# A change to a kernel

A Trainium2 kernel in Tile for eight cores. Each change is traced through the code before it is run; then its result is given, and at the end why.

## The inputs

From the reference program:

~~~python
D_MODEL = 1024
BATCH = 1
SEQ = 512
DEPTH = 2
GRID_W = 64
CTX_LEN = 256
N_MIXERS = 2
NORM_EPS = 1e-6
ATTN_HEADS = 16
ATTN_KV_HEADS = 4
HEAD_DIM = D_MODEL // ATTN_HEADS
ATTN_GROUP = ATTN_HEADS // ATTN_KV_HEADS
Q_WIDTH = ATTN_HEADS * HEAD_DIM
KV_WIDTH = ATTN_KV_HEADS * HEAD_DIM
QKV_WIDTH = Q_WIDTH + 2 * KV_WIDTH
AXIS_DIM = HEAD_DIM // 2
ROPE_THETA = 10000.0
Q_BLOCK = 128
HGRN_WIDTH = D_MODEL
HGRN_EXPAND = 128
HGRN_HEADS = HGRN_WIDTH // HGRN_EXPAND
HGRN_DK = HGRN_EXPAND
HGRN_DV = HGRN_WIDTH // HGRN_HEADS
HGRN_CHUNK = 64
FFN_HIDDEN = ((8 * D_MODEL // 3 + 255) // 256) * 256
N_ATTN_LAYERS = (DEPTH + 1) // 2
N_HGRN_LAYERS = DEPTH // 2
kernel_name = 'hybrid_gqa_hgrn2_adaln_prefix_dit'
_drawn_inputs = setup_float32
def setup_float32(seed: int = 0) -> dict:
    key = jax.random.key(0)
    ks = jax.random.split(key, 19)
    D = D_MODEL
    def nrm(k, shape, scale):
        return jax.random.normal(k, shape, jnp.float32) * scale
    return {
        'x': nrm(ks[0], (BATCH, SEQ, D), 1.0),
        'c': nrm(ks[1], (BATCH, D), 1.0),
        'ctx': nrm(ks[2], (BATCH, CTX_LEN, D), 1.0),
        'c_ctx': nrm(ks[3], (D,), 1.0),
        'ada_w': nrm(ks[4], (DEPTH, D, 6 * D), 0.5 * D ** -0.5),
        'ada_b': nrm(ks[5], (DEPTH, 6 * D), 0.02),
        'norm_mix_w': 1.0 + nrm(ks[6], (DEPTH, D), 0.05),
        'norm_ffn_w': 1.0 + nrm(ks[7], (DEPTH, D), 0.05),
        'attn_w_qkv': nrm(ks[8], (N_ATTN_LAYERS, D, QKV_WIDTH), D ** -0.5),
        'attn_q_norm': 1.0 + nrm(ks[9], (N_ATTN_LAYERS, HEAD_DIM), 0.05),
        'attn_k_norm': 1.0 + nrm(ks[10], (N_ATTN_LAYERS, HEAD_DIM), 0.05),
        'attn_w_o': nrm(ks[11], (N_ATTN_LAYERS, Q_WIDTH, D), Q_WIDTH ** -0.5),
        'hgrn_w_in': nrm(ks[12], (N_HGRN_LAYERS, D, 5 * HGRN_WIDTH), D ** -0.5),
        'hgrn_lb_logits': nrm(ks[13], (DEPTH, HGRN_WIDTH), 0.5),
        'hgrn_out_norm': 1.0 + nrm(ks[14], (N_HGRN_LAYERS, HGRN_WIDTH), 0.05),
        'hgrn_w_o': nrm(ks[15], (N_HGRN_LAYERS, HGRN_WIDTH, D), HGRN_WIDTH ** -0.5),
        'ffn_w_in': nrm(ks[16], (DEPTH, D, 2 * FFN_HIDDEN), D ** -0.5),
        'ffn_w_out': nrm(ks[17], (DEPTH, FFN_HIDDEN, D), FFN_HIDDEN ** -0.5),
        'final_norm_w': 1.0 + nrm(ks[18], (D,), 0.05),
    }
def setup_float32(seed=0):
    import zlib
    import numpy as np
    out = dict(_drawn_inputs(seed))
    spreads = {}
    factors = {'ctx': 3.822,
     'norm_mix_w': 3.68,
     'attn_q_norm': 8.0,
     'attn_k_norm': 8.0,
     'hgrn_out_norm': 7.002,
     'norm_ffn_w': 3.188}
    for name, (base, spread) in spreads.items():
        noise = np.random.default_rng([zlib.crc32(name.encode()), seed]).standard_normal(out[name].shape)
        drawn = base * np.exp(spread * noise) if base else spread * noise
        out[name] = __import__('jax').numpy.asarray(drawn.astype(out[name].dtype))
    for name, factor in factors.items():
        out[name] = (out[name] * factor).astype(out[name].dtype)
    return out
def setup_inputs():
    return {k: jnp.asarray(v).astype(jnp.bfloat16) for k, v in setup_float32(0).items()}
~~~

## The kernel

This version passes the check below. Parts that the changes do not touch are left out, as marked.

~~~python
import ml_dtypes
import numpy as np
import concourse.bass as bass
from concourse import mybir
BF = mybir.dt.bfloat16
F32 = mybir.dt.float32
FR = mybir.dt.float32r
U16 = mybir.dt.uint16
AF = mybir.ActivationFunctionType
OP = mybir.AluOpType
AX = mybir.AxisListType
G8 = [list(range(8))]
# ... lines 13 to 35 left out
def kernel(tc, ins, outs):
    nc = tc.nc
    V, A, P, T, S = nc.vector, nc.scalar, nc.gpsimd, nc.tensor, nc.sync
    out = outs[0]
    D = 1024
# ... lines 41 to 48 left out
    import contextlib
    es = contextlib.ExitStack()
    with es:
        W = es.enter_context(tc.sbuf_pool(name="w", bufs=1))
        K = es.enter_context(tc.sbuf_pool(name="k", bufs=1))
        X = es.enter_context(tc.sbuf_pool(name="x", bufs=2))
        PS = es.enter_context(tc.psum_pool(name="ps", bufs=4))
        PB = es.enter_context(tc.psum_pool(name="pb", bufs=2))
        def wt(shape, dt=BF, name=None, tag=None):
            return W.tile(shape, dt, name=name, tag=tag or name)
        def psb(name="mm"):
            return PS.tile([128, 512], F32, tag="mm", name=name)
        mod_all = [wt([128, 8, 12], F32, f"mod_all{l}") for l in range(2)]
        o0_all = [wt([128, 8, 256], BF, f"o0_all{p}") for p in range(3)]
        h1_all = [wt([128, 8, 260], BF, f"h1_all{p}") for p in range(3)]
# ... lines 64 to 69 stand in the diff
        sem_iter = iter(cc.sems)
        def gather(dst, src):
            sem = next(sem_iter)
            n = cc.remote_dma_broadcast_einops(dst[:], src, remote_sem=sem, repeat="R p f -> S p R f")
            cc.wait_inc(sem, n, acquire=[dst[:]])
        def alltoall(dst, src):
# ... lines 76 to 81 stand in the diff
        A.activation(epsd[:], epsd[:], AF.Exp)
        vrow1 = wt([16, 128], BF, "vrow1")
        A.dma_start(out=vrow1[0:8, :], in_=ins["c"][0, :].rearrange("(c p) -> c p", p=128))
        A.dma_start(out=vrow1[8:16, :], in_=ins["c_ctx"][:].rearrange("(c p) -> c p", p=128))
        identb = wt([128, 128], BF, "identb")
# ... lines 87 to 95 left out
        A.dma_start(out=vrow[32:44, :], in_=ins["ada_b"][:, :].rearrange("l (c p) -> (l c) p", p=128))
        P.dma_start(out=vrow[0:16, :], in_=ins["norm_mix_w"][:, :].rearrange("l (c p) -> (l c) p", p=128))
        P.dma_start(out=vrow[16:32, :], in_=ins["norm_ffn_w"][:, :].rearrange("l (c p) -> (l c) p", p=128))
        A.dma_start(out=vrow[44:52, :], in_=ins["hgrn_out_norm"][0, :].rearrange("(c p) -> c p", p=128))
        P.dma_start(out=vrow[52:60, :], in_=ins["final_norm_w"][:].rearrange("(c p) -> c p", p=128))
        P.dma_start(out=vrow[60:62, :], in_=ins["hgrn_lb_logits"][:, :])
        NV = 62
        xt = []
        mine0 = []
        def load_x(i):
            t = X.tile([128, D], BF, tag="t2k", bufs=7, name=f"x{i}")
# ... lines 107 to 113 left out
        wqkv = X.tile([128, 8, 256], BF, tag="send", name="wqkv")
# ... lines 115 to 122 left out
        A.dma_start(out=const[:], in_=const_d[:, :])
        identf = const[:, 0:128]
        rope = const[:, 128:512].rearrange("p (s i a c) -> p s i a c", s=3, i=4, a=2)
        qkw = wt([128, 2, 64], BF, "qkw")
        P.dma_start(out=qkw[:, 0, :], in_=ins["attn_q_norm"][0:1, :].partition_broadcast(128))
        P.dma_start(out=qkw[:, 1, :], in_=ins["attn_k_norm"][0:1, :].partition_broadcast(128))
        identr = wt([128, 128], FR, "identr")
# ... lines 130 to 132 left out
        def warm(n):
            ps = psb("ps_warm")
            for _ in range(n):
                T.matmul(ps[:], identb[:], wz[:], start=True, stop=True)
        wo0 = wt([128, 8, 128], BF, "wo0")
        hwi = wt([128, 8, 5, 128], BF, "hwi")
        wo1 = wt([128, 8, 128], BF, "wo1")
        fwi = [wt([128, 8, 2, 352], BF, "fwi0")]
        fwo = [wt([128, 3, D], BF, f"fwo{l}") for l in range(2)]
# ... lines 142 to 152 left out
        def load_group1():
            hold(wo0[0:1, 0, 0:1], mod_all[0][0:1, 0, 0:1])
            S.dma_start(out=wo0[:], in_=ins["attn_w_o"][0].rearrange("(c p) n -> p c n", p=128))
            load_ffn(0)
# ... lines 157 to 169 left out
        def rsq(dst, src, n):
            V.tensor_scalar(src, src, 1.0 / n, EPS, OP.mult, OP.add)
            P.tensor_tensor(dst, src, mhalf[:, 0:dst.shape[1]], OP.pow)
        pt = PS.tile([128, 96], BF, tag="mm", name="pt_c")
# ... lines 174 to 185 left out
        pv = PS.tile([128, 96], BF, tag="mm", name="pt_v")
        T.transpose(pv[:, 0:NV], vrow[0:NV, :], identb[0:NV, 0:NV])
# ... lines 188 to 192 left out
        onorm = vec[:, 44:52]
        fnorm = vec[:, 52:60]
        lbl = vec[:, 60:62]
        mods = []
        def mod_stage(l):
            ps = psb("ps_mod")
            for k in range(8):
                for j in range(6):
                    T.matmul(ps[:, 4 * j:4 * j + 4], adaw[l][:, k, j * 128:(j + 1) * 128],
                             sc[:, k].rearrange("p x l -> p (x l)"), start=k == 0 and j == 0, stop=k == 7, skip_group_check=True)
            mine = wt([128, 6, 2], F32, f"mod_mine{l}")
            psv = ps[:, 0:24].rearrange("p (j x l) -> p j x l", x=2, l=2)
            V.tensor_tensor(mine[:], psv[:, :, 0, :], adab[l].unsqueeze(2).to_broadcast([128, 6, 2]), OP.add)
# ... lines 206 to 224 stand in the diff
            g = wt([128, 2], F32, name)
            V.tensor_copy(g[:], src[:, bass.ds(vpid, 1), :].rearrange("p o l -> p (o l)"))
            return g
        def own_gate(l, at, name, f=1.0):
# ... lines 229 to 238 stand in the diff
        def transpose_x(p):
            for h in range(2):
                ps = PS.tile([128, 4, 256], BF, tag="mm", name="ps_xT")
                for c in range(4):
# ... lines 243 to 304 stand in the diff
        def qkv_mm(p):
            ps = psb("ps_qkv")
            n = 1 if p == 0 else 0
            for i in range(2):
                for k in range(8):
# ... lines 310 to 351 stand in the diff
                T.transpose(pq[:, 1, i, :], qk[:, i, 2:4, :].rearrange("p h d -> p (h d)"), identr[:])
            A.copy(qT[:, 256 * p:256 * p + 256], pq[:, 0].rearrange("p i n -> p (i n)").bitcast(F32))
            A.copy(kT[:, 256 * p:256 * p + 256], pq[:, 1].rearrange("p i n -> p (i n)").bitcast(F32))
        def attn_scores(i, h):
            ns = 2 if i < 2 else 6
            sl = slice(64 * h, 64 * h + 64)
            sc_ = PB.tile([128, 1024], F32, tag="sc", name="ps_sc")
            n = ns * 128
            for lo in range(0, n, 512):
                hi = min(n, lo + 512)
                T.matmul(sc_[:, lo:hi], qT[sl, i * 128:(i + 1) * 128], kT[sl, lo:hi], start=True, stop=True)
            st = X.tile([128, 4], F32, tag="ast", bufs=4, name="ast")
            V.tensor_reduce(st[:, 0:1], sc_[:, 0:n], AX.X, OP.max)
            V.tensor_scalar(st[:, 1:2], st[:, 0:1], -0.125, None, OP.mult)
            pr = X.tile([128, 768], BF, tag="t2k", bufs=7, name="prob")
# ... lines 367 to 401 stand in the diff
            V.tensor_copy(pay[:, 256:258], ps[:, 0:2])
            V.tensor_tensor(pay[:, 258:260], ps[:, 0:2], pay[:, 256:258], OP.subtract)
            gather(dst, pay[:])
        def proj_residual(src, wo, h, gate, n):
            ps = psb("ps_y")
            for k in range(8):
                T.matmul(ps[:, 0:n], wo[:, k, :], src(k), start=k == 0, stop=k == 7)
            V.scalar_tensor_tensor(h, ps[:, 0:n], gate, h, OP.mult, OP.add)
        def rstd_tok(hall):
            ss = X.tile([128, 2], F32, tag="rss", name="rss")
            V.tensor_reduce(ss[:], hall[:, :, 256:260].rearrange("p r (x i) -> p i r x", i=2), AX.XY, OP.add)
            rt = X.tile([128, 2], FR, tag="rst", bufs=6, name="rst")
            rsq(rt[:], ss[:], D)
            return rt
        def rstd_bcast(rt):
            ps = psb("ps_rb")
            for i in range(2):
                T.matmul(ps[:, i * 128:(i + 1) * 128], rt[:, i:i + 1].to_broadcast([128, 128]), identr[:], start=True, stop=True)
            rb = X.tile([128, 256], F32, tag="rb", name="rb")
            A.copy(rb[:], ps[:, 0:256])
            return rb
        HT = ((0, 128), (1, 128), (2, 96))
        def ffn_bias(l):
            shb = wt([128, 8, 2], BF, f"shb2_{l}")
            V.tensor_copy(shb[:], mods[l]["sh2"])
            ps = psb("ps_fb")
            for ht, m in HT:
                for au in range(2):
                    o = (ht * 2 + au) * 2
                    for k in range(8):
                        T.matmul(ps[0:m, o:o + 2], fwi[l][:, k, au, ht * 128:ht * 128 + m], shb[:, k, :], start=k == 0, stop=k == 7)
            fb = wt([128, 3, 2, 2], F32, f"fb{l}")
            V.tensor_copy(fb[:, 0:2].rearrange("p t a n -> p (t a n)"), ps[:, 0:8])
            V.tensor_copy(fb[0:96, 2].rearrange("p a n -> p (a n)"), ps[0:96, 8:12])
            fbh = wt([128, 3, 2], F32, f"fbh{l}")
# ... lines 437 to 480 stand in the diff
                T.matmul(ps[:, 0:256], identb[:], r[:, k, :], start=k == 0, stop=k == 7)
            V.scalar_tensor_tensor(h, ps[:, 0:256], gate, h, OP.mult, OP.add)
        def dump(n, ap):
            if DBG:
                DBG(nc, nc.sync, n, ap)
        def hp(p):
# ... lines 487 to 546 stand in the diff
        for j in range(4):
            for k in range(8):
                T.matmul(ps[:, 2 * j:2 * j + 2], hwi[:, k, j, :], shb1[:, k, :], start=k == 0, stop=k == 7)
        hb = wt([128, 4, 2], F32, "hb")
# ... lines 551 to 566 stand in the diff
        A.activation(lb[:, 0:1], lb[:, 0:1], AF.Exp)
        V.tensor_scalar(lb[:, 0:1], lb[:, 0:1], 1.0, None, OP.add)
        V.reciprocal(lb[:, 1:2], lb[:, 0:1])
        V.tensor_scalar(lb[:, 2:3], lb[:, 1:2], -1.0, 1.0, OP.mult, OP.add)
        V.tensor_scalar(lb[:, 2:3], lb[:, 2:3], 0.5, None, OP.mult)
        V.tensor_scalar(lb[:, 3:4], lb[:, 1:2], LB_FLOOR, lb[:, 2:3], OP.max, OP.add)
# ... lines 573 to 578 left out
        qgv = wt([128, 1792], BF, "qgv", tag="qkvh")
        qh, gh = qgv[:, 0:512], qgv[:, 512:1024]
        vh = qgv[:, 1024:1792].rearrange("p (j n) -> p j n", j=6)
        def hin(p):
# ... lines 583 to 593 stand in the diff
            V.tensor_tensor(tz[:], ps[:].rearrange("p (a t) -> p a t", a=2), rb2, OP.mult)
# ... lines 595 to 606 stand in the diff
                    for k in range(8):
                        T.matmul(ps[:, d * 256:(d + 1) * 256], hwi[:, k, d, :], hn[:, k, 0:256], start=k == 0, stop=k == 7)
                tq = X.tile([128, 2, 256], F32, tag="t2k", bufs=7, name="tq")
                V.tensor_tensor(tq[:], ps[:].rearrange("p (a t) -> p a t", a=2), rb2, OP.mult)
# ... lines 611 to 622 stand in the diff
        cx = cls[:, 1288:1548]
        for t in (cl[0], cl[1], cx):
            P.memset(t[:, 0:1], 0.0)
        def scan(dst, g, n):
            V.tensor_tensor_scan(dst, onesb[:, 0:1].to_broadcast([128, n]), g, 0.0, OP.mult, OP.add)
# ... lines 628 to 631 left out
        def refs(d, start, step, n):
            base = (256 if d == 0 else 0) + start
            return cl[d][:, base:base + (n - 1) * step + 1:step]
        npad = 0
        pads = {}
        for d in range(2):
            for B in (64, 32, 16):
                for r in ("q", "k"):
                    pads[d, B, r] = pad12[:, npad]
# ... lines 641 to 650 left out
        for d in range(2):
# ... lines 652 to 672 left out
                dd = X.tile([128, 512], F32, tag="t2k", bufs=7, name="dd")
# ... lines 674 to 693 left out
            dd = X.tile([128, 512], F32, tag="t2k", bufs=7, name="dd")
# ... lines 695 to 711 left out
            for j in range(4):
# ... lines 713 to 722 left out
                if (j % 2 == 0) == (d == 0):
                    o_ = j + 1 if d == 0 else j - 1
                    T.matmul(ps[:, o_ * 128:(o_ + 1) * 128], big[128][1][:, c], big[128][0][:, o_ * 128:(o_ + 1) * 128],
                             start=True, stop=True, skip_group_check=True)
                    lo, hi = min(lo, o_ * 128), max(hi, (o_ + 1) * 128)
                if (j < 2) == (d == 0):
                    t0 = 256 if d == 0 else 0
                    T.matmul(ps[:, t0:t0 + 256], big[256][1][:, c], big[256][0][:, t0:t0 + 256],
                             start=True, stop=True, skip_group_check=True)
                    lo, hi = min(lo, t0), max(hi, t0 + 256)
                (A.copy if j % 2 else V.tensor_copy)(arest[d][:, 2 + j, lo:hi], ps[:, lo:hi])
                av(vl(j), arest[d][:, 2 + j, lo:hi], lo, hi)
        oq = X.tile([128, 512], BF, tag="h1k", bufs=10, name="oq")
        A.activation(oq[:], po[:, 0:512], AF.Square)
        ps = psb("ps_oss")
        for j in range(4):
            T.matmul(ps[:, j:j + 1], oq[:, j * 128:(j + 1) * 128], onesb[:, 0:1], start=True, stop=True)
        oss = wt([128, 4], F32, "oss")
        ort = wt([128, 4], FR, "ort")
        V.tensor_scalar(oss[:], ps[:, 0:4], 4.0 / 128.0, 4.0 * EPS, OP.mult, OP.add)
        P.tensor_tensor(ort[:], oss[:], mhalf[:, 0:4], OP.pow)
        ps = psb("ps_orb")
        for j in range(4):
            T.matmul(ps[:, j * 128:(j + 1) * 128], ort[:, j:j + 1].to_broadcast([128, 128]), identr[:], start=True, stop=True)
        orr = X.tile([128, 512], F32, tag="t2k", bufs=7, name="orr")
        V.scalar_tensor_tensor(orr[:], gh, 1.0, ps[:], OP.add, OP.mult)
        opay = X.tile([128, 512], BF, tag="h1k", bufs=10, name="opay1")
# ... lines 750 to 772 stand in the diff
                for c in range(8):
                    T.transpose(ps[:, c, :], fin_all[p][:, c, i * 128:(i + 1) * 128], identb[:])
                ot = X.tile([128, D], BF, tag="t2k", bufs=7, name="ot")
                if i:
                    A.activation(ot[:], ps[:].rearrange("p c n -> p (c n)"), AF.Copy, scale=rt[:, i:i + 1].bitcast(F32))
                else:
# ... lines 779 to 781 stand in the diff
~~~

## The check

Each version is built for the chip and then run in the instruction-level simulator with its race detector on. The run must end, and the outputs must be finite and agree with the reference within bounds. A version can fail by a data race, a semaphore race, a deadlock, NaN or inf, wrong values, a read of memory that it has not written, or a refusal by the build. The simulator fills memory that was never written with NaN and refuses most reads of bytes that still belong to an earlier tile. Tile gives a tile its slot at its first write; tiles of one tag take their slots in the order in which the code first writes them, while other ready work may be reordered; a deadlock over slots is found when the kernel is built.

## Change 1, to the kernel above

~~~diff
--- before.py
+++ after.py
@@ -64,6 +64,7 @@
         r0 = [wt([128, 8, 256], BF, f"r0_{p}") for p in range(3)]
         h2_all, h3_all, fin_all, r1, o1_all = h1_all, h1_all, h1_all, r0, o0_all
         every = mod_all + o0_all + h1_all + r0
+        order = contextlib.ExitStack()
         cc = es.enter_context(
             tc.collective(replica_groups=G8, shared_outs=[t[:] for t in every], sems=26)
         )
@@ -76,6 +77,7 @@
             sem = next(sem_iter)
             n = cc.remote_dma_broadcast_einops(dst[:], src, remote_sem=sem, rearrange="R p S f -> S p R f")
             cc.wait_inc(sem, n, acquire=[dst[:]])
+        order.enter_context(tc.manual_schedule())
         pid = S.partition_id()
         epsd = wt([128, 1], F32, "epsd")
         V.memset(epsd[:], 0.0)
@@ -206,19 +208,19 @@
             V.tensor_tensor(mine[:], mine[:], psv[:, :, 1, :], OP.add)
             if l == 0:
                 mine0.append(mine)
-                P.tensor_copy(wqkv[0:1, 0, 128:129], mine[0:1, 0, 0:1])
+                V.tensor_copy(wqkv[0:1, 0, 128:129], mine[0:1, 0, 0:1])
                 load_wq(128, (pid // 2) * 64 + 1024, 64)
                 load_wq(192, (pid // 2) * 64 + 1280, 64)
                 for i in range(3, 6):
                     load_x(i)
             gather(mod_all[l], mine[:].rearrange("p j l -> p (j l)"))
+        def mod_use(l):
             m = mod_all[l][:].rearrange("p r (j l) -> p (r j) l", l=2)
             s1 = wt([128, 8, 2], F32, f"s1_{l}")
             s2 = wt([128, 8, 2], F32, f"s2_{l}")
             for dst, at, w in ((s1, 8, nmix[l]), (s2, 32, nffn[l])):
                 V.scalar_tensor_tensor(dst[:], m[:, at:at + 8, :], 1.0, w.unsqueeze(2).to_broadcast([128, 8, 2]), OP.add, OP.mult)
             mods.append(dict(s1=s1, s2=s2, sh1=m[:, 0:8, :], sh2=m[:, 24:32, :], m=m))
-        mod_stage(0)
         vpid = V.partition_id()
         ppid = P.partition_id()
         def own(src, name):
@@ -229,10 +231,6 @@
             g = wt([128, 2], F32, name)
             V.tensor_scalar(g[:], mods[l]["m"][:, bass.ds(vpid + at, 1), :].rearrange("p o l -> p (o l)"), f, None, OP.mult)
             return g
-        g1 = [own_gate(0, 16, "g1_0")]
-        g2 = [own_gate(0, 40, "g2_0", 0.5)]
-        s2o = [own(mods[0]["s2"], "s2o_0")]
-        load_group1()
         xT = wt([128, 8, 768], FR, "xT", tag="big2")
         ssx = wt([128, 6], F32, "ssx")
         rsx = wt([128, 6], F32, "rsx")
@@ -243,62 +241,56 @@
                     for i in range(2):
                         T.transpose(ps[:, c, i * 128:(i + 1) * 128], xt[2 * p + i][:, (4 * h + c) * 128:(4 * h + c + 1) * 128], identb[:])
                 (V.tensor_copy if h else A.copy)(xT[:, 4 * h:4 * h + 4, 256 * p:256 * p + 256], ps[:])
-        def sum_x(i, after=None):
+        def sum_x(i):
             junk = X.tile([128, D], BF, tag="junk", bufs=1, name="junk")
-            if after is not None:
-                V.tensor_copy(junk[0:1, 0:1], after.bitcast(F32))
-            if i < 5:
-                A.activation(junk[:], xt[i][:], AF.Square, accum_out=ssx[:, i:i + 1])
-            else:
-                V.scalar_tensor_tensor(junk[:], xt[i][:], 1.0, xt[i][:], OP.mult, OP.mult, accum_out=ssx[:, i:i + 1])
+            A.activation(junk[:], xt[i][:], AF.Square, accum_out=ssx[:, i:i + 1])
+        csw = wt([128, 2, 6, 2, 64], F32, "csw", tag="big3")
+        cw, sw = csw[:, 0], csw[:, 1]
+        def rope_weights():
+            for h in range(2):
+                w = qkw[:, h, :]
+                V.tensor_copy(cw[:, 0:2, h, :], w.unsqueeze(1).to_broadcast([128, 2, 64]))
+                wv = w.rearrange("p (a b c) -> p a b c", a=2, b=2)
+                for b in range(2):
+                    cv = cw[:, 2:6, h, :].rearrange("p i (a b c) -> p i a b c", a=2, b=2)[:, :, :, b, :]
+                    sv = sw[:, 2:6, h, :].rearrange("p i (a b c) -> p i a b c", a=2, b=2)[:, :, :, b, :]
+                    V.tensor_tensor(cv, rope[:, 0], wv[:, :, b, :].unsqueeze(1).to_broadcast([128, 4, 2, 16]), OP.mult)
+                    V.tensor_tensor(sv, rope[:, 1 + b], wv[:, :, 1 - b, :].unsqueeze(1).to_broadcast([128, 4, 2, 16]), OP.mult)
+        wr = [wt([128, 8, 256], FR, "wqkr0", tag="qkvh"), wt([128, 8, 256], FR, "wqkr1", tag="fwi1")]
+        def scale_w(n):
+            for c in range(8):
+                if c % 3 == 1:
+                    A.activation(wr[n][:, c, :], wqkv[:, c, :], AF.Copy, scale=mods[0]["s1"][:, c, n:n + 1])
+                else:
+                    V.tensor_scalar(wr[n][:, c, :], wqkv[:, c, :], mods[0]["s1"][:, c, n:n + 1], None, OP.mult)
+        mod_stage(0)
         transpose_x(0)
+        rope_weights()
         for i in range(3):
             sum_x(i)
         rsq(rsx[:, 0:2], ssx[:, 0:2], D)
-        csw = wt([128, 2, 6, 2, 64], F32, "csw", tag="big3")
-        cw, sw = csw[:, 0], csw[:, 1]
-        V.tensor_copy(cw[0:1, 0, 0, 0:1], mine0[0][0:1, 0, 0:1])
-        for h in range(2):
-            w = qkw[:, h, :]
-            V.tensor_copy(cw[:, 0:2, h, :], w.unsqueeze(1).to_broadcast([128, 2, 64]))
-            wv = w.rearrange("p (a b c) -> p a b c", a=2, b=2)
-            for b in range(2):
-                cv = cw[:, 2:6, h, :].rearrange("p i (a b c) -> p i a b c", a=2, b=2)[:, :, :, b, :]
-                sv = sw[:, 2:6, h, :].rearrange("p i (a b c) -> p i a b c", a=2, b=2)[:, :, :, b, :]
-                V.tensor_tensor(cv, rope[:, 0], wv[:, :, b, :].unsqueeze(1).to_broadcast([128, 4, 2, 16]), OP.mult)
-                V.tensor_tensor(sv, rope[:, 1 + b], wv[:, :, 1 - b, :].unsqueeze(1).to_broadcast([128, 4, 2, 16]), OP.mult)
-        warm(6)
-        transpose_x(1)
-        transpose_x(2)
-        warm(4)
+        warm(8)
+        mod_use(0)
         m0 = mods[0]
-        wr = [wt([128, 8, 256], FR, "wqkr0", tag="qkvh"), wt([128, 8, 256], FR, "wqkr1", tag="fwi1")]
         sh4 = wt([128, 8, 4], BF, "sh4")
         V.tensor_copy(sh4[:, :, 0:2], m0["sh1"])
         V.tensor_tensor(sh4[:, :, 2:4], m0["sh1"], sh4[:, :, 0:2], OP.subtract)
         ps = psb("ps_b4")
         for k in range(8):
             T.matmul(ps[0:4, 0:256], sh4[:, k, :], wqkv[:, k, :], start=k == 0, stop=k == 7)
+        scale_w(1)
         br = wt([4, 256], FR, "br")
         A.copy(br[:], ps[0:4, 0:256])
-        for n in (1, 0):
-            for c in range(8):
-                if c % 3 == 1:
-                    A.activation(wr[n][:, c, :], wqkv[:, c, :], AF.Copy, scale=m0["s1"][:, c, n:n + 1])
-                else:
-                    V.tensor_scalar(wr[n][:, c, :], wqkv[:, c, :], m0["s1"][:, c, n:n + 1], None, OP.mult)
-        ps = psb("ps_bb")
+        transpose_x(1)
+        scale_w(0)
+        psb_ = psb("ps_bb")
         for n in range(2):
             for x in range(2):
-                T.matmul(ps[:, n * 256:(n + 1) * 256], identr[0:4, 2 * x + n:2 * x + n + 1].to_broadcast([4, 128]), br[:], start=x == 0, stop=x == 1)
+                T.matmul(psb_[:, n * 256:(n + 1) * 256], identr[0:4, 2 * x + n:2 * x + n + 1].to_broadcast([4, 128]), br[:], start=x == 0, stop=x == 1)
         bbc = wt([128, 2, 256], F32, "bbc")
-        A.copy(bbc[:].rearrange("p n c -> p (n c)"), ps[:])
-        for i in range(3, 6):
-            sum_x(i, wr[0][0:1, 6, 0:1])
-            if i % 2:
-                rsq(rsx[:, i - 1:i + 1], ssx[:, i - 1:i + 1], D)
+        A.copy(bbc[:].rearrange("p n c -> p (n c)"), psb_[:])
+        load_group1()
         hT = wt([128, 768], F32, "hT")
-        P.tensor_copy(hT[:], xT[:, bass.ds(ppid, 1), :].rearrange("p o t -> p (o t)").bitcast(F32))
         qT = wt([128, 768], FR, "qT")
         kT = wt([128, 768], FR, "kT")
         vv = wt([128, 6, 64], BF, "vv")
@@ -310,42 +302,42 @@
                     t0 = (2 * p + i) * 128
                     T.matmul(ps[:, i * 256:(i + 1) * 256], xT[:, k, t0:t0 + 128], wr[n][:, k, :], start=k == 0, stop=k == 7)
             return ps
-        def qkv_piece(p, ps):
+        def qkv_a(p, ps):
             n = 1 if p == 0 else 0
             r = X.tile([128, 2, 256], F32, tag="t2k", bufs=7, name="qkv")
             for i in range(2):
                 V.scalar_tensor_tensor(r[:, i, :], ps[:, i * 256:(i + 1) * 256], rsx[:, 2 * p + i:2 * p + i + 1], bbc[:, n, :], OP.mult, OP.add)
-            P.tensor_copy(vv[:, 2 * p:2 * p + 2, :], r[:, :, 192:256])
             sq = X.tile([128, 2, 192], BF, tag="junk", bufs=1, name="qsq")
             ss = X.tile([128, 6], F32, tag="qss", name="qss")
             for i in range(2):
                 for h in range(3):
                     A.activation(sq[:, i, 64 * h:64 * h + 64], r[:, i, 64 * h:64 * h + 64], AF.Square, accum_out=ss[:, 3 * i + h:3 * i + h + 1])
-            rsq(ss[:], ss[:], 64)
             t1 = X.tile([128, 2, 192], F32, tag="t2k", bufs=7, name="qt1")
-            t2 = X.tile([128, 2, 192], F32, tag="t2k", bufs=7, name="qt2")
             tl = slice(2 * p, 2 * p + 2)
             V.tensor_tensor(t1[:, :, 0:128].rearrange("p i (h d) -> p i h d", h=2), r[:, :, 0:128].rearrange("p i (h d) -> p i h d", h=2),
                             cw[:, tl, 0, :].unsqueeze(2).to_broadcast([128, 2, 2, 64]), OP.mult)
             V.tensor_tensor(t1[:, :, 128:192], r[:, :, 128:192], cw[:, tl, 1, :], OP.mult)
             if p:
+                t2 = X.tile([128, 2, 192], F32, tag="t2k", bufs=7, name="qt2")
                 for i in range(2):
-                    for h, hn_, eng in ((0, 2, V if i else P), (2, 1, P)):
+                    for h, hn_, eng in ((0, 2, V if i else P), (2, 1, V)):
                         ov = t2[:, i, 64 * h:64 * (h + hn_)].rearrange("p (h a b c) -> p h a b c", h=hn_, a=2, b=2)
                         iv = r[:, i, 64 * h:64 * (h + hn_)].rearrange("p (h a b c) -> p h a b c", h=hn_, a=2, b=2)
                         for b in range(2):
                             sv = sw[:, 2 * p + i, 1 if h == 2 else 0, :].rearrange("p (a b c) -> p a b c", a=2, b=2)[:, :, b, :]
                             eng.tensor_tensor(ov[:, :, :, b, :], iv[:, :, :, 1 - b, :], sv.unsqueeze(1).to_broadcast([128, hn_, 2, 16]), OP.mult)
+            rsq(ss[:], ss[:], 64)
+            P.tensor_copy(vv[:, 2 * p:2 * p + 2, :], r[:, :, 192:256])
+            if p:
                 V.tensor_tensor(t1[:], t1[:], t2[:], OP.add)
+            return t1, ss
+        def qkv_b(p, t1, ss):
             qk = X.tile([128, 2, 4, 64], FR, tag="t2k", bufs=7, name="qk")
-            t1v = t1[:].rearrange("p i (h d) -> p (i h) d", h=3)
             V.tensor_tensor(qk[:, 0, 0:3, :], t1[:, 0, :].rearrange("p (h d) -> p h d", h=3),
                             ss[:, 0:3].unsqueeze(2).to_broadcast([128, 3, 64]), OP.mult)
-            for h in range(3):
-                A.activation(qk[:, 1, h, :], t1[:, 1, 64 * h:64 * h + 64], AF.Copy, scale=ss[:, 3 + h:4 + h])
+            V.tensor_tensor(qk[:, 1, 0:3, :], t1[:, 1, :].rearrange("p (h d) -> p h d", h=3),
+                            ss[:, 3:6].unsqueeze(2).to_broadcast([128, 3, 64]), OP.mult)
             V.tensor_copy(qk[:, :, 3, :], qk[:, :, 2, :].bitcast(F32))
-            return qk
-        def qk_T(p, qk):
             pq = PS.tile([128, 2, 2, 128], FR, tag="mm", name="ps_qkT")
             for i in range(2):
                 T.transpose(pq[:, 0, i, :], qk[:, i, 0:2, :].rearrange("p h d -> p (h d)"), identr[:])
@@ -367,35 +359,42 @@
             A.activation(pr[:, 0:n], sc_[:, 0:n], AF.Exp, bias=st[:, 1:2], scale=0.125, accum_out=st[:, 2:3])
             return st, pr
         attn_o = {}
-        def attn_out(i, h, st, pr):
+        def attn_tr(i, h, st, pr):
             ns = 2 if i < 2 else 6
             n = ns * 128
-            if h == 0:
-                attn_o[i] = X.tile([128, 128], BF, tag="o_tm", name="o_tm")
-                if i % 2 == 0:
-                    attn_o["pay"] = X.tile([128, 256], BF, tag="opay", name="opay")
-            o, pay = attn_o[i], attn_o["pay"]
             pT = PS.tile([128, 768], BF, tag="mm", name="ps_pT")
             for j in range(ns):
                 T.transpose(pT[:, j * 128:(j + 1) * 128], pr[:, j * 128:(j + 1) * 128], identb[:])
             pb = X.tile([128, 768], BF, tag="t2k", bufs=7, name="probT")
             (A.copy if h else V.tensor_copy)(pb[:, 0:n], pT[:, 0:n])
             V.reciprocal(st[:, 3:4], st[:, 2:3])
+            return i, h, st, pb
+        def attn_pv(i, h, st, pb):
+            ns = 2 if i < 2 else 6
+            if h == 0:
+                attn_o[i] = X.tile([128, 128], BF, tag="o_tm", name="o_tm")
+                if i % 2 == 0:
+                    attn_o["pay", i // 2] = X.tile([128, 256], BF, tag="opay", name="opay")
+            o, pay = attn_o[i], attn_o["pay", i // 2]
             po = psb("ps_o")
             for j in range(ns):
                 T.matmul(po[:, 0:64], pb[:, j * 128:(j + 1) * 128], vv[:, j, :], start=j == 0, stop=j == ns - 1)
             V.tensor_scalar(o[:, 64 * h:64 * h + 64], po[:, 0:64], st[:, 3:4], None, OP.mult)
+        def attn_oT(i, h):
             if h == 1:
+                o, pay = attn_o[i], attn_o["pay", i // 2]
                 pT2 = PS.tile([128, 128], BF, tag="mm", name="ps_oT")
                 T.transpose(pT2[:], o[:], identb[:])
                 A.copy(pay[:, (i % 2) * 128:(i % 2) * 128 + 128], pT2[:])
                 if i % 2:
                     gather(o0_all[i // 2], pay[:])
-        def payload(h, dst, s):
+        def payload_a(h, s):
             pay = X.tile([128, 260], BF, tag="pay", name="pay")
             sq = X.tile([128, 256], BF, tag="psq", name="psq")
             A.activation(sq[:], h, AF.Square)
             V.tensor_scalar(pay[:, 0:256], h, s, None, OP.mult)
+            return pay, sq
+        def payload_b(pay, sq, dst):
             ps = psb("ps_ss")
             for i in range(2):
                 T.matmul(ps[:, i:i + 1], sq[:, i * 128:(i + 1) * 128], onesb[:, 0:1], start=True, stop=True)
@@ -437,44 +436,53 @@
             V.tensor_scalar(fbh[:, 0:2], fb[:, 0:2, 0, :], 0.5, None, OP.mult)
             V.tensor_scalar(fbh[0:96, 2], fb[0:96, 2, 0, :], 0.5, None, OP.mult)
             return fb, fbh
-        def ffn_piece(l, hall, fbs, n, dst):
-            fb, fbh = fbs
-            act = X.tile([128, 3, 256], BF, tag="act", name="act")
-            rb = None
-            for ht, m in HT:
-                ps = psb("ps_ff")
-                for au in range(2):
+        class Ffn:
+            def __init__(self, l, hall, fbs, n, dst):
+                self.l, self.hall, self.fbs, self.n, self.dst = l, hall, fbs, n, dst
+                self.ps, self.au, self.tt, self.ab = {}, {}, {}, {}
+                self.actt = self.sendt = None
+            def rs(self):
+                self.rt = rstd_tok(self.hall)
+            def rb(self):
+                self.rbt = rstd_bcast(self.rt)
+            def mm(self, ht, aus=(0, 1)):
+                m = HT[ht][1]
+                if 0 in aus:
+                    self.ps[ht] = psb("ps_ff")
+                for au in aus:
                     for k in range(8):
-                        T.matmul(ps[0:m, au * 256:(au + 1) * 256], fwi[l][:, k, au, ht * 128:ht * 128 + m], hall[:, k, 0:256],
-                                 start=k == 0, stop=k == 7)
-                if rb is None:
-                    rb = rstd_bcast(rstd_tok(hall))
+                        T.matmul(self.ps[ht][0:m, au * 256:(au + 1) * 256], fwi[self.l][:, k, au, ht * 128:ht * 128 + m],
+                                 self.hall[:, k, 0:256], start=k == 0, stop=k == 7)
+            def post_a(self, ht):
+                m = HT[ht][1]
+                fb, fbh = self.fbs
+                n = self.n
                 au_ = X.tile([128, 2, 256], F32, tag="t2k", bufs=7, name="au")
-                V.tensor_tensor(au_[0:m], ps[0:m, :].rearrange("p (a t) -> p a t", a=2),
-                                rb[0:m, :].unsqueeze(1).to_broadcast([m, 2, 256]), OP.mult)
+                V.tensor_tensor(au_[0:m], self.ps[ht][0:m, :].rearrange("p (a t) -> p a t", a=2),
+                                self.rbt[0:m, :].unsqueeze(1).to_broadcast([m, 2, 256]), OP.mult)
                 ab = X.tile([128, 256], BF, tag="silu", bufs=4, name="ab")
                 tt = X.tile([128, 256], BF, tag="silu", bufs=4, name="tt")
                 A.activation(tt[0:m, :], au_[0:m, 0, :], AF.Tanh, scale=0.5, bias=fbh[0:m, ht, n:n + 1])
                 A.activation(ab[0:m, :], au_[0:m, 0, :], AF.Identity, bias=fb[0:m, ht, 0, n:n + 1])
+                self.au[ht], self.tt[ht], self.ab[ht] = au_, tt, ab
+            def post_b(self, ht):
+                m = HT[ht][1]
+                tt, ab, au_ = self.tt[ht], self.ab[ht], self.au[ht]
+                if self.actt is None:
+                    self.actt = X.tile([128, 3, 256], BF, tag="act", name="act")
                 V.scalar_tensor_tensor(tt[0:m, :], tt[0:m, :], 1.0, ab[0:m, :], OP.add, OP.mult)
-                V.scalar_tensor_tensor(act[0:m, ht, :], au_[0:m, 1, :], fb[0:m, ht, 1, n:n + 1], tt[0:m, :], OP.add, OP.mult)
-                yield
-            send = X.tile([128, 8, 256], BF, tag="send", name="send")
-            for c in range(0, 8, 2):
+                V.scalar_tensor_tensor(self.actt[0:m, ht, :], au_[0:m, 1, :], self.fbs[0][0:m, ht, 1, self.n:self.n + 1], tt[0:m, :], OP.add, OP.mult)
+            def out(self, c):
+                if self.sendt is None:
+                    self.sendt = X.tile([128, 8, 256], BF, tag="send", name="send")
                 ps = psb("ps_fo")
                 for d in range(2):
                     for ht, m in HT:
-                        T.matmul(ps[:, d * 256:(d + 1) * 256], fwo[l][0:m, ht, (c + d) * 128:(c + d + 1) * 128], act[0:m, ht, :],
-                                 start=ht == 0, stop=ht == 2)
-                cp = A.copy if (c // 2) % 2 else V.tensor_copy
-                cp(send[:, c:c + 2, :].rearrange("p c n -> p (c n)"), ps[:])
-                if c < 6:
-                    yield
-            alltoall(dst, send[:])
-        def run(gen, n=99):
-            for _ in range(n):
-                if next(gen, "end") == "end":
-                    return
+                        T.matmul(ps[:, d * 256:(d + 1) * 256], fwo[self.l][0:m, ht, (2 * c + d) * 128:(2 * c + d + 1) * 128],
+                                 self.actt[0:m, ht, :], start=ht == 0, stop=ht == 2)
+                (A.copy if c % 2 else V.tensor_copy)(self.sendt[:, 2 * c:2 * c + 2, :].rearrange("p c n -> p (c n)"), ps[:])
+                if c == 3:
+                    alltoall(self.dst, self.sendt[:])
         def ffn_sum(r, h, gate):
             ps = psb("ps_rs")
             for k in range(8):
@@ -487,60 +495,129 @@
             return hT[:, 256 * p:256 * p + 256]
         def gl(p):
             return 1 if p == 0 else 0
-        def wo_stage0(p):
+        stash = {}
+        def wo_a0(p):
             proj_residual(lambda k: o0_all[p][:, k, :], wo0, hp(p), g1[0][:, gl(p):gl(p) + 1], 256)
-            payload(hp(p), h1_all[p], s2o[0][:, gl(p):gl(p) + 1])
-        def sum_stage0(p):
+            stash["w", p] = payload_a(hp(p), s2o[0][:, gl(p):gl(p) + 1])
+        def wo_b0(p):
+            payload_b(*stash["w", p], h1_all[p])
+        def sum_a0(p):
             ffn_sum(r0[p], hp(p), g2[0][:, gl(p):gl(p) + 1])
-            payload(hp(p), h2_all[p], s1o[:, gl(p):gl(p) + 1])
-        pss = [qkv_mm(p) for p in range(3)]
+            stash["s", p] = payload_a(hp(p), s1o[:, gl(p):gl(p) + 1])
+        def sum_b0(p):
+            payload_b(*stash["s", p], h2_all[p])
+        pss = [qkv_mm(0), qkv_mm(1)]
+        transpose_x(2)
+        sum_x(3)
+        qa = [qkv_a(0, pss[0])]
+        sum_x(4)
+        sum_x(5)
+        pss.append(qkv_mm(2))
+        for p in (1, 2):
+            rsq(rsx[:, 2 * p:2 * p + 2], ssx[:, 2 * p:2 * p + 2], D)
+        qa.append(qkv_a(1, pss[1]))
+        qkv_b(0, *qa[0])
+        g1 = [own_gate(0, 16, "g1_0")]
+        g2 = [own_gate(0, 40, "g2_0", 0.5)]
+        s2o = [own(mods[0]["s2"], "s2o_0")]
+        qa.append(qkv_a(2, pss[2]))
+        qkv_b(1, *qa[1])
         fb0 = ffn_bias(0)
-        qks = [qkv_piece(0, pss[0])]
-        for p in range(3):
-            if p < 2:
-                qks.append(qkv_piece(p + 1, pss[p + 1]))
-            qk_T(p, qks[p])
         hold(adaw[1][0:1, 0, 0:1], vv[0:1, 0, 0:1])
         load_group2()
+        P.tensor_copy(hT[:], xT[:, bass.ds(ppid, 1), :].rearrange("p o t -> p (o t)").bitcast(F32))
+        F = [Ffn(0, h1_all[p], fb0, gl(p), r0[p]) for p in range(3)]
+        units = [(i, h) for i in range(6) for h in range(2)]
+        nu = len(units)
+        sc_st, tr_st = {}, {}
+        def mod1():
+            mod_use(1)
+            g1.append(own_gate(1, 16, "g1_1"))
+            g2.append(own_gate(1, 40, "g2_1", 0.5))
+            s2o.append(own(mods[1]["s2"], "s2o_1"))
+            return own(mods[1]["s1"], "s1o_1")
+        for step in range(nu + 3):
+            if step == 4:
+                qkv_b(2, *qa[2])
+            if step < nu:
+                sc_st[step] = attn_scores(*units[step])
+            if 2 <= step < nu + 2:
+                attn_pv(*tr_st[step - 2])
+            if 1 <= step <= nu:
+                tr_st[step - 1] = attn_tr(*units[step - 1], *sc_st[step - 1])
+            if 3 <= step:
+                attn_oT(*units[step - 3])
+            if step == 8:
+                wo_a0(0)
+            if step == 9:
+                wo_b0(0)
+                mod_stage(1)
+            if step == 11:
+                F[0].rs()
+                F[0].mm(0, (0,))
+            if step == 12:
+                F[0].mm(0, (1,))
+                F[0].rb()
+                s1o = mod1()
+                m1 = mods[1]
+            if step == 13:
+                wo_a0(1)
+                F[0].mm(1)
+                F[0].post_a(0)
+            if step == 14:
+                wo_b0(1)
+        fno = wt([128, 1], F32, "fno")
+        V.tensor_copy(fno[:], fnorm[:, bass.ds(vpid, 1)])
+        F[0].mm(2)
+        F[0].post_a(1)
+        F[0].post_b(0)
+        F[0].post_a(2)
+        F[0].post_b(1)
+        F[0].post_b(2)
+        F[1].rs()
+        F[1].mm(0)
+        F[0].out(0)
+        F[0].out(1)
+        wo_a0(2)
+        F[0].out(2)
+        F[0].out(3)
+        wo_b0(2)
         ap2 = wt([128, 24, 512], BF, "arest_pads", tag="big2")
         arest = [ap2[:, 6 * d:6 * d + 6] for d in range(2)]
         pad12 = ap2[:, 12:24]
-        f0 = [ffn_piece(0, h1_all[p], fb0, gl(p), r0[p]) for p in range(3)]
-        units = [(i, h) for i in range(6) for h in range(2)]
-        prev = None
-        for step, u in enumerate(units + [None]):
-            cur = u and (*u, *attn_scores(*u))
-            if prev:
-                attn_out(*prev)
-            prev = cur
-            if step == 5:
-                mod_stage(1)
-                m1 = mods[1]
-                g1.append(own_gate(1, 16, "g1_1"))
-                g2.append(own_gate(1, 40, "g2_1", 0.5))
-                s1o = own(m1["s1"], "s1o_1")
-                s2o.append(own(m1["s2"], "s2o_1"))
-                fno = wt([128, 1], F32, "fno")
-                V.tensor_copy(fno[:], fnorm[:, bass.ds(vpid, 1)])
-            if step == 6:
-                wo_stage0(0)
-            if step in (9, 10):
-                run(f0[0], 1)
-            if step == 11:
-                wo_stage0(1)
-        run(f0[0])
-        for i in range(12):
+        adiag = [wt([128, 512], BF, f"adiag{d}", tag="qT" if d == 0 else "kT") for d in range(2)]
+        F[1].rb()
+        F[1].mm(1)
+        F[1].post_a(0)
+        for i in range(6):
             P.memset(pad12[:, i, :], 0.0)
-        adiag = [wt([128, 512], BF, f"adiag{d}", tag="qT" if d == 0 else "kT") for d in range(2)]
+        F[1].mm(2)
+        F[1].post_a(1)
+        F[1].post_b(0)
+        F[1].post_a(2)
+        F[1].post_b(1)
+        F[1].post_b(2)
+        F[2].rs()
+        F[2].mm(0)
+        F[1].out(0)
+        sum_a0(0)
+        F[1].out(1)
+        F[1].out(2)
+        sum_b0(0)
+        F[1].out(3)
+        F[2].rb()
+        F[2].mm(1)
+        F[2].post_a(0)
+        F[2].mm(2)
+        F[2].post_a(1)
+        F[2].post_b(0)
+        F[2].post_a(2)
+        F[2].post_b(1)
+        F[2].post_b(2)
+        for i in range(6, 12):
+            P.memset(pad12[:, i, :], 0.0)
         for d in range(2):
             P.memset(adiag[d][:], 0.0)
-        for k in range(8):
-            P.tensor_scalar(wo1[:, k, :], wo1[:, k, :], onorm[:, k:k + 1], None, OP.mult)
-        wo_stage0(2)
-        dump("hmid0", hT[:])
-        run(f0[1], 3)
-        sum_stage0(0)
-        run(f0[1])
         shb1 = wt([128, 8, 2], BF, "shb1")
         V.tensor_copy(shb1[:], m1["sh1"])
         ps = psb("ps_hb")
@@ -551,16 +628,20 @@
         hbh = wt([128, 4, 2], F32, "hbh")
         V.tensor_copy(hb[:].rearrange("p j n -> p (j n)"), ps[:, 0:8])
         V.tensor_scalar(hbh[:].rearrange("p j n -> p (j n)"), ps[:, 0:8], 0.5, None, OP.mult)
+        F[2].out(0)
+        sum_a0(1)
+        F[2].out(1)
+        F[2].out(2)
+        sum_b0(1)
+        F[2].out(3)
         ps = psb("ps_vb")
         for n in range(2):
             for k in range(8):
                 T.matmul(ps[:, n * 128:(n + 1) * 128], shb1[:, k, n:n + 1].to_broadcast([128, 128]), hwi[:, k, 4, :], start=k == 0, stop=k == 7)
         bv = wt([128, 2, 128], F32, "bv")
         V.tensor_copy(bv[:].rearrange("p n c -> p (n c)"), ps[:, 0:256])
-        run(f0[2], 3)
-        sum_stage0(1)
-        run(f0[2])
-        dump("hend0", hT[:])
+        for k in range(8):
+            P.tensor_scalar(wo1[:, k, :], wo1[:, k, :], onorm[:, k:k + 1], None, OP.mult)
         lb = wt([128, 5], F32, "lb")
         V.tensor_tensor(lb[:, 0:1], lbl[:, 0:1], lbl[:, 1:2], OP.subtract)
         V.tensor_scalar(lb[:, 0:1], lb[:, 0:1], 80.0, None, OP.min)
@@ -583,11 +664,15 @@
             n = gl(p)
             hn = h2_all[p]
             t0 = 256 * p
+            rt = rstd_tok(hn)
             ps = psb("ps_z")
             for d in range(2):
                 for k in range(8):
                     T.matmul(ps[:, d * 256:(d + 1) * 256], hwi[:, k, 2 + d, :], hn[:, k, 0:256], start=k == 0, stop=k == 7)
-            rt = rstd_tok(hn)
+            psv = psb("ps_v")
+            for i in range(2):
+                for k in range(8):
+                    T.matmul(psv[:, i * 128:(i + 1) * 128], hn[:, k, i * 128:(i + 1) * 128], hwi[:, k, 4, :], start=k == 0, stop=k == 7)
             rb = rstd_bcast(rt)
             rb2 = rb[:].unsqueeze(1).to_broadcast([128, 2, 256])
             tz = X.tile([128, 2, 256], F32, tag="t2k", bufs=7, name="tz")
@@ -595,12 +680,8 @@
             for d in range(2):
                 A.activation(sg[d][:, t0:t0 + 256], tz[:, d, :], AF.Tanh, scale=0.5, bias=hbh[:, 2 + d, n:n + 1])
                 V.tensor_scalar(kk[d][:, t0:t0 + 256], sg[d][:, t0:t0 + 256], noml, oml, OP.mult, OP.add)
-            ps = psb("ps_v")
             for i in range(2):
-                for k in range(8):
-                    T.matmul(ps[:, i * 128:(i + 1) * 128], hn[:, k, i * 128:(i + 1) * 128], hwi[:, k, 4, :], start=k == 0, stop=k == 7)
-            for i in range(2):
-                V.scalar_tensor_tensor(vh[:, 2 * p + i, :], ps[:, i * 128:(i + 1) * 128], rt[:, i:i + 1].bitcast(F32), bv[:, n, :], OP.mult, OP.add)
+                V.scalar_tensor_tensor(vh[:, 2 * p + i, :], psv[:, i * 128:(i + 1) * 128], rt[:, i:i + 1].bitcast(F32), bv[:, n, :], OP.mult, OP.add)
             if p > 0:
                 ps = psb("ps_qg")
                 for d in range(2):
@@ -611,12 +692,15 @@
                 A.activation(qh[:, t0 - 256:t0], tq[:, 0, :], AF.Identity, bias=hb[:, 0, n:n + 1])
                 A.activation(gh[:, t0 - 256:t0], tq[:, 1, :], AF.Tanh, scale=0.5, bias=hbh[:, 1, n:n + 1])
         hin(0)
-        sum_stage0(2)
+        sum_a0(2)
+        warm(4)
+        sum_b0(2)
         hin(1)
         hin(2)
         fwi.append(wt([128, 8, 2, 352], BF, "fwi1"))
         hold(fwi[1][0:1, 0, 0, 0:1], qh[0:1, 511:512])
         load_ffn(1)
+        order.close()
         A.activation(sgw[:, 2:4, :].rearrange("p d t -> p (d t)"), sgw[:, 0:2, :].rearrange("p d t -> p (d t)"), AF.Ln, scale=oml, bias=lbf)
         cls = wt([128, 1552], F32, "cls", tag="big3")
         cl = [cls[:, 0:772], cls[:, 772:1288]]
@@ -750,23 +834,52 @@
         V.tensor_tensor(opay[:], po[:, 0:512], orr[:], OP.mult)
         for p in range(2):
             gather(o1_all[p], opay[:, 256 * p:256 * p + 256])
+        order.enter_context(tc.manual_schedule())
+        fb1 = ffn_bias(1)
+        G = [Ffn(1, h3_all[p], fb1, 0, r1[p]) for p in range(2)]
+        pays = []
         for p in range(2):
             proj_residual(lambda k: o1_all[p][:, k, :], wo1, hp(p + 1), g1[1][:, 0:1], 256)
-            payload(hp(p + 1), h3_all[p], s2o[1][:, 0:1])
+            pays.append(payload_a(hp(p + 1), s2o[1][:, 0:1]))
+            if p:
+                warm(2)
+            payload_b(*pays[p], h3_all[p])
         dump("hmid1", hT[:])
-        fb1 = ffn_bias(1)
-        f1 = [ffn_piece(1, h3_all[p], fb1, 0, r1[p]) for p in range(2)]
-        def sum_stage1(p):
+        def sum_a1(p):
             ffn_sum(r1[p], hp(p + 1), g2[1][:, 0:1])
-            payload(hp(p + 1), fin_all[p], fno[:, 0:1])
-        run(f1[0])
-        run(f1[1], 3)
-        sum_stage1(0)
-        run(f1[1])
+            stash["t", p] = payload_a(hp(p + 1), fno[:, 0:1])
+        def sum_b1(p):
+            payload_b(*stash["t", p], fin_all[p])
+        warm(8)
+        for g in G:
+            g.rs()
+            g.mm(0)
+            if g is G[1]:
+                for c in range(4):
+                    G[0].out(c)
+            g.rb()
+            g.mm(1)
+            g.post_a(0)
+            g.mm(2)
+            g.post_a(1)
+            g.post_b(0)
+            g.post_a(2)
+            g.post_b(1)
+            g.post_b(2)
+        warm(2)
+        sum_a1(0)
+        G[1].out(0)
+        G[1].out(1)
+        sum_b1(0)
+        G[1].out(2)
+        G[1].out(3)
         dump("hend1", hT[:])
         for p in range(2):
             if p:
-                sum_stage1(1)
+                sum_a1(1)
+                warm(2)
+                sum_b1(1)
+                warm(6)
             rt = rstd_tok(fin_all[p])
             for i in range(2):
                 ps = PS.tile([128, 8, 128], BF, tag="mm", name="ps_fT")
@@ -779,3 +892,4 @@
                     V.tensor_scalar(ot[:], ps[:].rearrange("p c n -> p (c n)"), rt[:, i:i + 1].bitcast(F32), None, OP.mult)
                 t0 = 256 * p + 128 * i
                 S.dma_start(out=out[0, t0:t0 + 128, :], in_=ot[:])
+        order.close()
~~~

### Trace

1. The hunks in order.
   - `order`: an ExitStack, entered with `tc.manual_schedule()` before `pid`, closed after `load_ffn(1)`, entered again before `fb1`.
   - `mod_stage`: the touch of `wqkv` moves from P to V; `mod_use(l)` is split off.
   - `g1`, `g2`, `s2o`, `load_group1` move later.
   - `sum_x` is all on A; `rope_weights` and `scale_w` become functions; `transpose_x(1)` and `(2)` move.
   - `qkv_piece` becomes `qkv_a`/`qkv_b`; tags `t2k` (7), `qss` (2), `junk` (1).
   - `attn_out` becomes `attn_tr`, `attn_pv`, `attn_oT`; tags `ast`, `o_tm`, `opay`, `mm`.
   - `payload` becomes `_a`/`_b`; `ffn_piece` becomes class `Ffn`; tags `silu` (4), `act`, `send`, `rb`, `mm`.
   - The main order is rewritten; `hin` hoists `rstd_tok` and the `psv` matmuls; the tail is rewritten with `warm` calls.

2. The new regime. If instructions keep code order, a slot cycle needs a tile whose first write comes in the code before the last access of the tile it must replace. So the question is how many tiles of a tag are live at each point. An earlier-to-later wait alone cannot close a cycle.

3. Names first. `mod_use(0)` runs before `m0 = mods[0]`, before `scale_w`, and before `own_gate`. `vpid` is set after the definition of `mod_use` and before the first `own`. `s1o` and `m1` are set at step 12 by `s1o = mod1()`; `sum_a0` first runs after the loop. `mod1` appends to `g1`, which exists by then. `fno` is made before `sum_a1`. `stash` and `hp` precede their calls. All are bound.

4. Start of the chain. `transpose_x(0)` fills xT 0:256, `sum_x(0..2)` fills ssx 0..2, and `rsq(rsx[:, 0:2]...)` reads 0..1. `qkv_mm(0)` reads wr[1] and xT tiles 0,1; `qkv_mm(1)` needs wr[0] (`scale_w(0)` precedes) and `transpose_x(1)` (precedes). `qkv_mm(2)` follows `transpose_x(2)`. ssx 3..5 are written by `sum_x(3)`, `(4)`, `(5)` before the `rsq` loop over p=1,2, which precedes `qkv_a(1)`. No unwritten column is read.

5. `mm` there (4 one-bank slots): pss[0], pss[1] are live and `transpose_x(2)` adds two, making four, with `ps_bb` already drained by `A.copy(bbc...)`. `qkv_a(0)` drains pss[0], then `qkv_mm(2)` takes a slot. At `qkv_b(0)`, pss[2] plus `pq` is two. Fits.

6. `t2k` (7). x0..x5 hold six. Does `qkv_a(0)` find room for r and t1? `transpose_x(2)` and `sum_x(3)` precede it, so x4 and x5 alone remain, wanted by `sum_x(4)`, `(5)`: 2 + 2 = 4. At `qkv_a(1)`: t1_0, r1, t1_1, t2_1, four. `qkv_b(0)` adds qk, five at most. `qss`: ss_0 and ss_1 are live together; ss_2 is first written in `qkv_a(2)`, after `qkv_b(0)` read ss_0. Two slots suffice. `junk` is written and never read later, so one slot serves.

7. `qkv_a` operands: `P.tensor_copy(vv...)` and the P rope products use SBUF only, as does the V form that replaces part of them; the Trainium skill's PSUM page bars GpSimd from PSUM, and the PSUM read `ps[:, i * 256...]` stays on V. t2 is covered: h=0 gives columns 0:128, h=2 gives 128:192, both b halves. `qkv_b` multiplies i=1 by `ss[:, 3:6]`, the same values the old ACT scale used.

8. Attention loop, nu=12, steps 0..14.
   - Step 0: scores(0) on i=0, keys 0:256, from `qkv_b(0)`.
   - Step 4: `qkv_b(2)` comes before scores(4), unit (2,0), the first reader of keys 512:768. Good.
   - Step s: pr_s, pr_{s-1}, pb_{s-1}, pb_{s-2} are live, four; t1_2 and qk make six at worst near step 4. `ast`: s, s-1, s-2, three of four.
   - `o_tm`: o_i is first written at 2i+2 and last read at 2i+4; o_{i+2} starts at 2i+6. Two slots.
   - Last: step 14 runs `attn_oT(5,1)`, which gathers o0_all[2] before `wo_a0(2)`.
   - Gather o0_all[0] is unit 3, step 6, before `wo_a0(0)` at 8; o0_all[1] is unit 7, step 10, before `wo_a0(1)` at 13.

9. PSUM inside `Ffn.mm`: step 11 writes columns 0:256, step 12 writes 256:512 with a new start. A start clears bits of the whole bank, by the Trainium skill's PSUM page, yet the first group has finished and its data stays. ps[0] lives from 11 to `post_a(0)` at 13, next to transients `ps_o`, `ps_pT`, `ps_oT`, `ps_y`, `ps_rb` and ps[1], each with its reader directly after. Under four.

10. `silu` (4): post_a(0) two, post_a(1) four, `post_b(0)` frees two, post_a(2) four, then post_b(1), post_b(2). Every F and G sequence has this order. `act` is freed by `out(3)` before the next Ffn's `post_b(0)`. `send`: F[2].out(0) replaces F[0]'s buffer, whose `alltoall` was issued earlier. `rb`: one Ffn's is dead before the next `rb()`. `hin` holds ps_z, psv, ps_rb: three `mm`.

11. Cross-core reuse: h2_all is h1_all. Could a peer's h2[0] land while F[0] still reads h1_all[0] here? A peer sends it in `sum_b0(0)` after `ffn_sum(r0[0])`, which needs this core's `alltoall`; that follows every `out`, hence act, `post_b`, all three `mm` and, through `rbt`, `rs`. The chain holds. For h3 the peer needs this core's o1, which depends on all `hin`; for fin it needs r1. o1 over o0 and r1 over r0 are separated the same way by a full round of gathers.

12. Moved reuse of tags: `ap2` (`big2`) is first written by the memset of pad12 after the hT copy and `qkv_mm(2)` read xT. `adiag` (`qT`/`kT`) follows the last score. `fwi1` follows wqkr1. pad12 rows 0..5 then 6..11 are all cleared. `wo1` is scaled by onorm before `proj_residual(... wo1 ...)`. The targets of `load_group2`, and the engine that `hold` uses, are in left-out lines.

13. Tail: G[1].mm(0) holds one bank over G[0].out(0..3); `warm` tiles have no reader and fall free. Semaphores: 2 + 3·4 + 2·4 = 22 of 26. `order` may be re-entered after `close()`, as an ExitStack allows.

14. Weighing. No fault was found. The riskiest access is the remote h2 write over h1_all under the new interleaving, closed by `ffn_sum(r0[p], ...)` before `payload_b`; next is the fixed order with `silu` exactly full, closed by `post_b(0)` standing before `post_a(2)`. The residual risk is a slot cycle in unseen loads. The forecast is a pass.

Verdict before the run: it passes the check (chance of passing: 80 in 100).

### Result

The version passed the check.

## Why change 1 passed

A near version read memory that it had not written, or went out of bounds:

~~~text
concourse.bass_interp.WorkerFailure: Worker process crashed during simulation: 1 (exit code 1), 2 (exit code 1), 3 (exit code 1), 4 (exit code 1), 5 (exit code 1), 6 (exit code 1), 7 (exit code 1), 8 (exit code 1)
Worker 1 raised RuntimeError: Attempt to read data for sbuf tensor opay_754 (id: 115) accessed memory that's partially uninitialized
(The other workers' errors are in this exception's `raised`, and on stderr.)
~~~

From that version to this one:

~~~diff
--- before.py
+++ after.py
@@ -375,6 +375,6 @@
                 attn_o[i] = X.tile([128, 128], BF, tag="o_tm", name="o_tm")
                 if i % 2 == 0:
-                    attn_o["pay"] = X.tile([128, 256], BF, tag="opay", name="opay")
-            o, pay = attn_o[i], attn_o["pay"]
+                    attn_o["pay", i // 2] = X.tile([128, 256], BF, tag="opay", name="opay")
+            o, pay = attn_o[i], attn_o["pay", i // 2]
             po = psb("ps_o")
             for j in range(ns):
@@ -383,5 +383,5 @@
         def attn_oT(i, h):
             if h == 1:
-                o, pay = attn_o[i], attn_o["pay"]
+                o, pay = attn_o[i], attn_o["pay", i // 2]
                 pT2 = PS.tile([128, 128], BF, tag="mm", name="ps_oT")
                 T.transpose(pT2[:], o[:], identb[:])
~~~

The place that could break most easily is the payload tile of the delayed attention pipeline. At each `step` the loop runs `attn_pv` on unit `step - 2` and afterwards `attn_oT` on unit `step - 3`. At step 6 `attn_pv` handles unit 4, (2,0), and allocates a new `opay` tile. `attn_oT` then handles unit 3, (1,1), which still belongs to the first payload.

The key `attn_o["pay", i // 2]` keeps them apart. Unit (1,1) has 1 // 2 = 0, so it fills columns 128:256 of the tile whose columns 0:128 were filled at step 4 by unit (0,1), and `gather(o0_all[i // 2], pay[:])` reads a fully written tile.

The near version used the one key `"pay"`. At step 6 it had already been rebound to the new tile, so only columns 128:256 were written before the gather of all 256. That fits `sbuf tensor opay_754` being "partially uninitialized". The message names the tile but not the reading instruction. In the printed code only `gather(o0_all[i // 2], pay[:])` reads an `opay` tile, and the call at step 6 is the first that meets a half-written one.

The removed `attn_out` used one key safely, since each unit's whole work ran in one call: unit (1,1) gathered its payload before unit (2,0) rebound the key. The deciding rule comes from the code: Python name binding at the call. The refusal of unwritten bytes comes from the message.

On a chip. No chip run of this version is shown, and a pass in the simulator leaves that open.

The trace in hindsight. The pass was foreseen, but no step tested the deciding line. Step 8 came nearest: "Gather o0_all[0] is unit 3, step 6" is right, yet it does not note that unit 4's `attn_pv` allocates a new payload tile earlier in that same step. Step 14 names the h2 write and `silu` as the risks and omits `opay`.

Step 8 is false in "are live, four": `attn_pv` last reads pb_{s-2} before `attn_tr` writes pb_{s-1}, so three are live. Its "six at worst" during `qkv_b(2)` recounts to four: pr_3, pb_2, t1_2, qk. Both stay within seven slots. Step 6's "five at most" is likewise a loose bound: r1 and t2_1 are dead when `qkv_b(0)` writes qk, so t1_0, t1_1 and qk are live.

Step 5 is false in "adds two, making four": `transpose_x(2)` copies its first `ps_xT` tile out before it writes the second, so three `mm` tiles are live. Step 9 is false in "each with its reader directly after" for ps[1]: it is written at step 13 and read by `post_a(1)` after the loop and after `F[0].mm(2)`; the count still stays under four. Step 3 credits `m1` to `s1o = mod1()`, but the next line, `m1 = mods[1]`, sets it.

Step 12 left `load_group2` and `hold` open as left-out lines; the simulator pass settles those doubts for the simulator only.

To carry over. When a per-unit function is split into stages run some steps apart, check every shared dictionary entry: list the step that rebinds it and the step of its last use, and give it a key per owner if the rebinding comes first.
